# A change to a kernel

A Trainium2 kernel in raw Bass. Each change is traced through the code before it is run; then its result is given, and at the end why.

## The inputs

From the reference program:

~~~python
D_MODEL = 1024
BATCH = 1
SEQ = 256
DEPTH = 2
DEC_BATCH = 8
DEC_SEQ = 16
PAST_LEN = 512
CHUNK = 64
Q_BLOCK = 128
HEAD_DIM = 64
H_SB = 6
H_FOX = 6
H_DSA = 6
MIX_W = 6 * 64
IDX_HEADS = 4
IDX_DIM = 64
TOPK_MAX = 256
N_BRANCH = 3
D_FF = 2816
ROPE_THETA = 10000.0
EPS = 1e-6
FFN_RES = 0.5
N_MOD = 9
N_NORM = 6
SPLIT_SIZES = (3 * MIX_W, 3 * MIX_W, H_FOX, 3 * MIX_W, IDX_HEADS * IDX_DIM, IDX_DIM, IDX_HEADS, N_BRANCH * D_MODEL)
N_IN = 9 * MIX_W + H_FOX + IDX_HEADS * IDX_DIM + IDX_DIM + IDX_HEADS + N_BRANCH * D_MODEL
kernel_name = 'hybrid_streaming_sb_fox_dsa_step'
_drawn_inputs = setup_inputs
def setup_inputs(seed: int = 0) -> dict:
    key = jax.random.key(seed)
    ks = jax.random.split(key, 21)
    def nrm(k, shape):
        return jax.random.normal(k, shape, dtype=jnp.float32)
    kv_sb = (DEPTH, DEC_BATCH, PAST_LEN, H_SB, HEAD_DIM)
    kv_fox = (DEPTH, DEC_BATCH, PAST_LEN, H_FOX, HEAD_DIM)
    kv_dsa = (DEPTH, DEC_BATCH, PAST_LEN, H_DSA, HEAD_DIM)
    return {
        'x_prompt': nrm(ks[0], (BATCH, SEQ, D_MODEL)),
        'x_sample': nrm(ks[1], (DEC_BATCH, DEC_SEQ, D_MODEL)),
        'cache_sb_k': nrm(ks[2], kv_sb),
        'cache_sb_v': nrm(ks[3], kv_sb),
        'cache_fox_k': nrm(ks[4], kv_fox),
        'cache_fox_v': nrm(ks[5], kv_fox),
        'cache_fox_logf': jax.nn.log_sigmoid(1.0 + 0.5 * nrm(ks[6], (DEPTH, DEC_BATCH, PAST_LEN, H_FOX))),
        'cache_dsa_k': nrm(ks[7], kv_dsa),
        'cache_dsa_v': nrm(ks[8], kv_dsa),
        'cache_dsa_kidx': nrm(ks[9], (DEPTH, DEC_BATCH, PAST_LEN, IDX_DIM)),
        'c_prompt': nrm(ks[10], (BATCH, D_MODEL)),
        'c_sample': nrm(ks[11], (DEC_BATCH, D_MODEL)),
        'norm_g': 1.0 + 0.05 * nrm(ks[12], (DEPTH, N_NORM, D_MODEL)),
        'w_ada': nrm(ks[13], (DEPTH, D_MODEL, N_MOD * D_MODEL)) * (0.5 * D_MODEL ** -0.5),
        'b_ada': 0.02 * nrm(ks[14], (DEPTH, N_MOD * D_MODEL)),
        'ffn_w_in': nrm(ks[15], (DEPTH, 2, D_MODEL, 2 * D_FF)) * D_MODEL ** -0.5,
        'ffn_w_out': nrm(ks[16], (DEPTH, 2, D_FF, D_MODEL)) * D_FF ** -0.5,
        'w_in': nrm(ks[17], (DEPTH, D_MODEL, N_IN)) * D_MODEL ** -0.5,
        'b_forget': 1.0 + 0.1 * nrm(ks[18], (DEPTH, H_FOX)),
        'w_branch': nrm(ks[19], (DEPTH, N_BRANCH, MIX_W, D_MODEL)) * MIX_W ** -0.5,
        'w_out': nrm(ks[20], (DEPTH, D_MODEL, D_MODEL)) * D_MODEL ** -0.5,
    }
def setup_inputs(seed=0):
    import zlib
    import numpy as np
    out = dict(_drawn_inputs(seed))
    spreads = {}
    factors = {}
    for name, (base, spread) in spreads.items():
        noise = np.random.default_rng([zlib.crc32(name.encode()), seed]).standard_normal(out[name].shape)
        drawn = base * np.exp(spread * noise) if base else spread * noise
        out[name] = __import__('jax').numpy.asarray(drawn.astype(out[name].dtype))
    for name, factor in factors.items():
        out[name] = (out[name] * factor).astype(out[name].dtype)
    return out
~~~

## The kernel

This version passes the check below. Parts that the changes do not touch are left out, as marked.

~~~python
import concourse.bass as bass
from concourse import mybir
from contextlib import ExitStack, contextmanager
ALU = mybir.AluOpType
ACT = mybir.ActivationFunctionType
AXX = mybir.AxisListType.X
F32 = mybir.dt.float32
P = 128
D = 1024
KD = D // P
NPROMPT = 256
NB = 8
NT = 16
NSAMPLE = NB * NT
T = NPROMPT + NSAMPLE
TT = T // P
DEPTH = 2
PAST = 512
KEYS = PAST + NT
PC = PAST // P
NH = 6
HD = 64
NPAIR = NH // 2
MIX = NH * HD
NBR = 3
SB, FOX, DSA = range(NBR)
IH = 4
FF = 2816
NFF = FF // P
NC = 9
NMOD = 9
EPS = 1e-6
SCALE = HD ** -0.5
TOPK_P = NPROMPT // 4
TOPK_S = KEYS // 4
NEG = -1e30
TAKEN = -3e38
COL_QKV = [0, 3 * MIX, 6 * MIX + NH]
COL_F = 6 * MIX
COL_IDX = 9 * MIX + NH
# ... lines 41 to 50 stand in the diff
U_IN = [N_ADA0, 0]
U_OUT = [U_IN[0] + N_IN, 0]
U_PROJ = U_OUT[0] + N_OUT
U_GATE = U_PROJ + N_PROJ
U_BRANCH = U_GATE + N_GATE
U_WOUT = U_BRANCH + N_BRANCH
U_IN[1] = U_WOUT + N_WOUT
U_OUT[1] = U_IN[1] + N_IN
UNITS = U_OUT[1] + N_OUT
assert UNITS % 2 == 0
Y_BASE = [0, 2 * KD, KD]
NSTEP = NB * NBR
assert TOPK_P % 8 == 0 and TOPK_S // 8 == 2 * NB
def program(nc, t):
    with ExitStack() as ctx:
        def sb(name, width):
            return ctx.enter_context(nc.sbuf_tensor(name, [P, width], F32))
        def sem(name):
            return ctx.enter_context(nc.semaphore(name))
        X = sb("X", KD * T)[:, :].rearrange("p (k t) -> p k t", k=KD)
        H = sb("H", KD * T)[:, :].rearrange("p (k t) -> p k t", k=KD)
        BIG = sb("BIG", 24 * T)
        QR = sb("QR", 12960)
        RING = sb("RING", 2 * 4096)
        QKTR = sb("QKT", NBR * 2 * NPAIR * NPROMPT)
        QKT = QKTR[:, :].rearrange("p (r i a t) -> p r i a t", r=NBR, i=2, a=NPAIR)
        QBLK = sb("QBLK", NBR * NPAIR * NB * 32)[:, :].rearrange(
            "p (r a b c) -> p r a b c", r=NBR, a=NPAIR, b=NB)
        OTR = sb("OT", NBR * NPAIR * T)
        OT = OTR[:, :].rearrange("p (g t) -> p g t", t=T)
        MOD = sb("MOD", NMOD * KD * NC)[:, :].rearrange("p (m c) -> p m c", c=NC)
        BGR = sb("BGR", P)
        BG = sb("BG", 120)
        MASKS = sb("MASKS", 3 * 2 * NPROMPT)[:, :].rearrange("p (r q k) -> p r q k", r=3, q=2)
        IDENT = sb("IDENT", P)
        ONES = sb("ONES", 32)
# ... lines 87 to 91 left out
        MFOX = sb("MFOX", NT)
# ... lines 93 to 119 left out
        GS, GX, LFC = qr(QX, KEYS), qr(QX + KEYS, KEYS), qr(QX + 2 * KEYS, PC * 48)
# ... lines 121 to 130 left out
        KIC = OTR[:, o:o + PC * NB * HD].rearrange("p (c w) -> p c w", c=PC); o += PC * NB * HD
# ... lines 132 to 143 left out
        KC = QKTR[:, 0:3 * PC * MIX].rearrange("p (s c w) -> p s c w", s=3, c=PC)
        VC = qr(3072, 3840).rearrange("p (s c w) -> p s c w", s=2, c=PC + 1)
# ... lines 146 to 158 left out
        PS = ctx.enter_context(nc.psum_tensor("PS", [P, 8, 512], F32))
        g_s = nc.dram_tensor("scr_g_sample", (NB * NH, KEYS), F32, kind="Internal").ap()
# ... lines 161 to 179 left out
        stored, nf_stored, kidx_stored = sem("stored"), sem("nf_stored"), sem("kidx_stored")
# ... lines 181 to 189 left out
        po_ready, po_copied = sem("ppo_ready"), sem("ppo_copied")
        k_full = [sem("k_full0"), sem("k_full1"), sem("k_full2")]
        v_full = [sem("v_full0"), sem("v_full1")]
        k_used, o_ready, o_free = sem("k_used"), sem("o_ready"), sem("o_free")
        pv_ready, ou_ready = sem("pv_ready"), sem("ou_ready")
# ... lines 195 to 199 left out
        gate_ready, gate_taken, gate_open = sem("gate_ready"), sem("gate_taken"), sem("gate_open")
# ... lines 201 to 203 left out
        def settle(eng):
            eng.sem_inc(settled, 1)
        @contextmanager
        def loop(eng, start, end):
            settle(eng)
            with eng.Fori(start, end) as i:
                yield i
        def chained(eng, chain):
            n = [0]
            def begin():
                settle(eng)
# ... lines 215 to 221 left out
        def sample_cols(ap):
            return ap[:, :, NPROMPT:T].rearrange("p k (b t) -> p k b t", b=NB)
# ... lines 224 to 228 left out
        def _(sp):
# ... lines 230 to 288 left out
            for l in range(DEPTH):
# ... lines 290 to 322 left out
                for c in range(PC):
                    sp.dma_start(LFC[:, c * 48:c * 48 + 48].rearrange("p (b h) -> p b h", b=NB),
                                 t["cache_fox_logf"][l][:, c * P:c * P + P, :].rearrange("b p h -> p b h")).then_inc(gc_full, 16)
                for c in range(PC):
                    sp.dma_start(KIC[:, c, :].rearrange("p (b d) -> p b d", b=NB),
# ... lines 328 to 332 left out
                for b in range(NB):
                    sp.dma_start(GS[b * NH:(b + 1) * NH, PAST:KEYS],
                                 t["o_fox_logf_s"][l, b].rearrange("t h -> h t"),
                                 allow_slow_non_contiguous=True).then_inc(gn_full, 16)
                sp.wait_ge(g_ready, l * 2 + 1)
                sp.dma_start(g_s, GX[0:48, :]).then_inc(g_stored, 16)
                sp.wait_ge(g_ready, l * 2 + 2)
                sp.dma_start(g_p, RSTD[0:NH, 0:NPROMPT]).then_inc(g_stored, 16)
                def gates(g):
                    u = U_GATE + g
                    sp.wait_ge(gate_ready, l * 24 + 3 * (g - 1))
                    load(u, by_k(u, w, COL_GATE + g * MIX, MIX))
                for g in range(2, 4):
                    gates(g)
                sp.wait_ge(g_stored, l * 32 + 32)
                sp.wait_ge(is_done, l + 1)
                sp.dma_start(GB, g_p.rearrange("(o h) k -> o h k", o=1).to_broadcast([P, NH, NPROMPT])).then_inc(gb_full, 16)
                gates(4)
                gates(5)
                sp.wait_ge(stored, l * 208 + 208)
                settle(sp)
                sp.wait_ge(s_ready, l * 6 + 6)
                settle(sp)
                def load_keys(s):
                    r, b = divmod(s, NB)
                    ck = t[("cache_sb_k", "cache_fox_k", "cache_dsa_k")[r]]
                    sp.wait_ge(k_used, l * NSTEP + s + 1)
                    settle(sp)
                    sp.dma_start(KC[:, s % 3, :, :],
                                 ck[l, b].rearrange("(c p) h d -> p c (h d)", p=P)).then_inc(k_full[s % 3], 16)
                def load_bias(s):
                    r, b = divmod(s, NB)
                    if r != SB:
                        sp.wait_ge(zs_ready, l * NSTEP + s + 1)
                        settle(sp)
                    for h in range(NH):
                        if r == FOX:
                            sp.dma_start(BX[s % 2][h * NT:(h + 1) * NT, :],
                                         g_s[b * NH + h:b * NH + h + 1, :].to_broadcast([NT, KEYS])).then_inc(bx_full[s % 2], 16)
# ... lines 372 to 401 stand in the diff
                for i in range(N_BRANCH):
                    u = U_BRANCH + i
                    if i < 2:
                        sp.wait_ge(gate_ready, l * 24 + 21 + 3 * i)
                        sp.wait_ge(msk_stored, l * 16 + 16)
                    else:
                        sp.wait_ge(br_ready, l * 24 + 6 * (i - 1))
                    load(u, by_k(u, w, i * 256, 256, k=9))
                w = t["w_out"][l].rearrange("(k p) n -> p k n", p=P)
                for i in range(N_WOUT):
                    u = U_WOUT + i
                    sp.wait_ge(br_ready, l * 24 + 18 + 6 * i)
                    load(u, by_k(u, w, i * 512, 512))
                swiglu_weights(l, 1, [lambda: sp.wait_ge(y_ready, l * 24 + Y_BASE[2] + 4),
                                      lambda: sp.wait_ge(y_ready, l * 24 + Y_BASE[2] + 8)])
        @block.tensor
        def _(pe):
            def full(l, u0, more=0):
                pe.wait_ge(slot_full[u0 % 2], l * (16 * UNITS) + more * 32 + 32 * (u0 // 2 + 1))
            pe.wait_ge(in_x, 32)
            pe.wait_ge(in_k, 80)
            for g in range(6):
                pe.wait_ge(xt_free, g + 1)
                for j in range(4):
                    k, tt = 4 * (g % 2) + j, g // 2
                    mm = pe.transpose(PS[:, g % 2, j * P:(j + 1) * P],
                                      qr(tt * 1024 + k * P, P), IDENT[:, :])
                mm.then_inc(xt_ready, 1)
            pe.wait_ge(c_ready, 1)
            for k in range(KD):
                mm = pe.transpose(PS[:, 2, k * NC:(k + 1) * NC], BIG[0:NC, 3 * D + k * P:3 * D + (k + 1) * P], IDENT[0:NC, 0:NC])
            mm.then_inc(ct_ready, 1)
            pe.wait_ge(x_turned, 1)
            pe.wait_ge(c_silu, 1)
            def mean_square(l, n):
# ... lines 437 to 510 left out
                                mm.then_inc(y_ready, 1)
                        if half == 0:
                            mm.then_inc(half_used, 1)
            for l in range(DEPTH):
                mean_square(l, 0)
                pe.wait_ge(bg_full, l * 32 + 32)
                pe.transpose(PS[:, 7, 0:120], BGR[0:120, :], IDENT[0:120, 0:120]).then_inc(bg_ready, 1)
                for a in range(N_ADA0):
                    full(l, a)
                    ada_unit(l, a, ring(a % 2, KD, 512))
                    ada_turned(l, a)
                swiglu_in(l, 0)
                swiglu_out(l, 0)
                pe.wait_ge(ada_full, l * 384 + 384)
                ada_unit(l, N_ADA - 1, ADA)
                mean_square(l, 1)
                ada_turned(l, N_ADA - 1)
                mean_square(l, 2)
                for i in range(N_PROJ):
                    full(l, U_PROJ + i)
                    width = MIX if i < 9 else NIDX + NH
                    w = ring((U_PROJ + i) % 2, KD, width)
                    for tt in range(TT):
                        pe.wait_ge(p_free, l * 30 + (3 * i + tt + 1))
                        for k in range(KD):
                            if i == 0 and tt == 0:
                                h_is_ready(l, 1, k)
                            mm = pe.matmul(PS[:, tt, 0:width], H[:, k, tt * P:(tt + 1) * P], w[:, k, :],
                                           start=(k == 0), stop=(k == KD - 1))
                        mm.then_inc(p_ready, 1)
                pe.wait_ge(p_free, l * 30 + 30 + 3)
                pe.wait_ge(gc_full, l * 64 + 64)
                pe.wait_ge(logf_ready, l + 1)
                settle(pe)
                for c in range(PC):
                    pe.transpose(PS[0:48, 5, c * P:(c + 1) * P], LFC[:, c * 48:c * 48 + 48], IDENT[:, :])
                for tt in range(2):
                    mm = pe.transpose(PS[0:NH, 6, tt * P:(tt + 1) * P], LF[:, 0, tt, :], IDENT[:, :])
                mm.then_inc(gt_ready, 1)
                def gate_tile(n, bank):
                    u = U_GATE + n // 3
                    if n % 3 == 0:
                        full(l, u)
                    if n >= 2:
                        pe.wait_ge(gate_taken, l * 24 + n - (1 if n < GATES else 0))
                    w = ring(u % 2, KD, MIX)
                    for k in range(KD):
                        mm = pe.matmul(PS[:, bank, 0:T], w[:, k, (n % 3) * P:(n % 3 + 1) * P], H[:, k, :],
                                       start=(k == 0), stop=(k == KD - 1))
                    mm.then_inc(gate_ready, 1)
                for n in range(GATES):
                    gate_tile(n, n % 2)
                pe.wait_ge(rope_done, l + 1)
                n = 0
                for r in range(NBR):
                    for tt in range(TT):
                        for i in range(2):
                            pe.wait_ge(qk_free, l * 18 + (n + 1))
                            for a in range(NPAIR):
                                mm = pe.transpose(PS[:, 3 + n % 2, a * P:(a + 1) * P],
# ... lines 571 to 576 stand in the diff
                    pe.wait_ge(it_free, l * 8 + (tt + 1))
# ... lines 578 to 583 stand in the diff
                mm.then_inc(it_ready, 1)
                pe.wait_ge(it_free, l * 8 + 4)
                pe.transpose(PS[:, 6, 0:P], KI2[:, 2, :], IDENT[:, :]).then_inc(it_ready, 1)
                pe.wait_ge(ki_full, l * 64 + 64)
                for bp in range(4):
                    pe.wait_ge(it_free, l * 8 + (5 + bp))
                    for c in range(PC):
# ... lines 591 to 597 stand in the diff
                        s = slice(64 * (h % 2), 64 * (h % 2) + 64)
                        mm = pe.matmul(PS[:, 2 * qt + h % 2, (h // 2) * 256:(h // 2) * 256 + 256],
                                       QIT[s, h // 2, qt * P:(qt + 1) * P], KITP[s, :], start=True, stop=True)
                    mm.then_inc(is_ready, 1)
                def prompt_scores(it):
                    r, qt = it // 2, it % 2
                    if it:
                        pe.wait_ge(z_taken, l * 6 + it)
                    for h in range(NH):
                        s = slice(64 * (h % 2), 64 * (h % 2) + 64)
                        mm = pe.matmul(PS[:, 2 * (h % 2) + h // 4, (h // 2 % 2) * 256:(h // 2 % 2) * 256 + 256],
                                       QKT[s, r, 0, h // 2, qt * P:(qt + 1) * P], QKT[s, r, 1, h // 2, :],
                                       start=True, stop=True)
                    mm.then_inc(s_ready, 1)
                pe.wait_ge(it_free, l * 8 + 10)
                for h in range(IH):
                    if h >= 2:
                        pe.wait_ge(relu_ready, l * 6 + (h + 1))
                    for half in range(2):
                        for bp in range(4):
                            mm = pe.matmul(PS[:, 4 + 2 * (h % 2) + half, 0:264], QIP[:, h, bp * P:(bp + 1) * P],
                                           KIT[:, bp, half * 264:(half + 1) * 264], start=(bp == 0), stop=(bp == 3))
                    mm.then_inc(is_ready, 1)
# ... lines 621 to 630 stand in the diff
                    for g in range(3):
                        n = 3 * it + g
                        if n >= 2:
                            pe.wait_ge(pt_copied, l * 18 + (n - 1))
                        for j in range(4):
                            mm = pe.transpose(PS[:, 5 + n % 2, j * P:(j + 1) * P],
                                              EP[:, 2 * g + j // 2, (j % 2) * P:(j % 2 + 1) * P], IDENT[:, :])
                        mm.then_inc(pt_ready, 1)
                    if it + 2 < 6:
                        prompt_scores(it + 2)
                    if it:
                        pe.wait_ge(po_copied, l * 6 + it)
                    pe.wait_ge(pt_copied, l * 18 + (3 * it + 3))
                    for h in range(NH):
                        for kt in range(2):
                            mm = pe.matmul(PS[64 * (h % 2):64 * (h % 2) + 64, 7, (h // 2) * P:(h // 2 + 1) * P],
                                           VT[:, r, kt, h * HD:(h + 1) * HD],
                                           PTP[:, (h % 2) * NPAIR + h // 2, kt, :],
# ... lines 649 to 655 stand in the diff
                    pe.wait_ge(kt_free, l * NSTEP + s + 1)
                    for a in range(NPAIR):
                        for c in range(PC):
                            mm = pe.transpose(PS[:, a, c * P:(c + 1) * P], KC[:, s % 3, c, a * P:(a + 1) * P], IDENT[:, :])
                    mm.then_inc(kt_ready, 1)
                def output(s):
                    pe.wait_ge(ou_ready, l * NSTEP + s + 2)
                    settle(pe)
                    pe.transpose(PS[:, 7, P:P + 96], OU[0:96, :], IDENT[0:96, 0:96]).then_inc(o_ready, 1)
                def turn_probs(s):
                    if s < NB:
                        pe.wait_ge(ps_ready, l * NB + s + 1)
                    else:
                        pe.wait_ge(es_ready, l * NSTEP + s + 1)
                    pe.wait_ge(st_copied, l * NSTEP + s)
                    for c in range(PC):
                        pe.transpose(PS[:, 6, c * 96:(c + 1) * 96], ES[s % 2][0:96, c * P:(c + 1) * P], IDENT[0:96, 0:96])
                    pe.transpose(PS[0:NT, 6, 384:480], ES[s % 2][0:96, PAST:KEYS], IDENT[0:96, 0:96]).then_inc(st_ready, 1)
                def values(s):
                    pe.wait_ge(v_full[s % 2], l * (NSTEP * 16) + 32 * (s // 2 + 1))
                    pe.wait_ge(ou_ready, l * NSTEP + s + 1)
                    pe.wait_ge(o_free, l * NSTEP + s + 1)
                    pe.wait_ge(st_copied, l * NSTEP + s + 1)
                    for c in range(PC + 1):
                        n = P if c < PC else NT
                        for a in range(NPAIR):
                            mm = pe.matmul(PS[32 * a:32 * a + 32, 7, 0:P], PTS[0:n, c, a * 32:(a + 1) * 32],
                                           VC[0:n, s % 2, c, a * P:(a + 1) * P], start=(c == 0), stop=(c == PC))
                    mm.then_inc(pv_ready, 1)
                def step(s):
                    pe.wait_ge(kt_free, l * NSTEP + s + 2)
                    pe.wait_ge(qc_ready, l * NSTEP + s + 1)
                    pe.wait_ge(zs_ready, l * NSTEP + s + 2)
                    for half in range(2):
                        for a in range(NPAIR):
                            mm = pe.matmul(PS[32 * a:32 * a + 32, 4 + half, 0:264], QC[:, s % 2, a * 32:(a + 1) * 32],
                                           KT[s % 2][:, a, half * 264:(half + 1) * 264], start=True, stop=True)
                    mm.then_inc(ss_ready, 1)
                    if s >= 2:
                        output(s - 2)
                    if s >= 1:
                        turn_probs(s - 1)
                    if s + 2 < NSTEP:
                        turn(s + 2)
                    if s in GATE_STEP:
                        gate_tile(GATE_STEP[s], 3)
                    if s >= 1:
                        values(s - 1)
                turn(0)
                turn(1)
                for s in range(NSTEP):
                    step(s)
                output(NSTEP - 2)
                turn_probs(NSTEP - 1)
                values(NSTEP - 1)
                output(NSTEP - 1)
                pe.wait_ge(o_free, l * 24 + 24 + 1)
                for i in range(N_BRANCH):
                    full(l, U_BRANCH + i)
                    w = ring((U_BRANCH + i) % 2, 9, 256)
                    for m in range(2):
                        for n in range(NBR):
                            pe.wait_ge(br_free, l * 24 + (6 * i + 3 * m + n + 1))
                            for k in range(NPAIR):
                                mm = pe.matmul(PS[:, n, 0:T], w[:, 3 * n + k, m * P:(m + 1) * P], OT[:, 3 * n + k, :],
                                               start=(k == 0), stop=(k == NPAIR - 1))
                            mm.then_inc(br_ready, 1)
                pe.wait_ge(mg_ready, l * 8 + 8)
                for i in range(N_WOUT):
                    full(l, U_WOUT + i)
                    w = ring((U_WOUT + i) % 2, KD, 512)
                    for m in range(4):
                        pe.wait_ge(y_free, l * 24 + (Y_BASE[2] + 4 * i + m + 1))
                        for k in range(KD):
                            mm = pe.matmul(PS[:, m % 2, 0:T], w[:, k, m * P:(m + 1) * P], MG[:, k, :],
                                           start=(k == 0), stop=(k == KD - 1))
                        mm.then_inc(y_ready, 1)
                mean_square(l, 3)
                mean_square(l, 4)
                swiglu_in(l, 1)
                swiglu_out(l, 1)
                mean_square(l, 5)
            pe.wait_ge(x_ready, 8 + 48)
            for g in range(6):
                pe.wait_ge(xt_free, 6 + g + 1)
# ... lines 741 to 745 left out
        def _(act):
# ... lines 747 to 793 left out
            for l in range(DEPTH):
# ... lines 795 to 821 left out
                act.wait_ge(logf_ready, l + 1)
                act.dma_start(t["o_fox_logf_s"][l].rearrange("b t h -> (b t) h"), LF[:, 0, 2, :]).then_inc(nf_stored, 16)
                act.dma_start(t["o_fox_logf_p"][l].rearrange("o (t p) h -> p (o t) h", p=P), LF[:, 0, 0:2, :]).then_inc(stored, 16)
                act.wait_ge(gt_ready, l + 1)
                begin()
                link(A(GS[0:48, 0:PAST], PS[0:48, 5, :], ACT.Copy))
                A(VAR[0:NH, 0:NPROMPT], PS[0:NH, 6, 0:NPROMPT], ACT.Copy).then_inc(gt_copied, 1)
                def take_gate(n, bank):
                    act.wait_ge(gate_ready, l * 24 + (n + 1))
                    A(G[:, n, :], PS[:, bank, 0:T], ACT.Copy).then_inc(gate_taken, 1)
                act.wait_ge(p_free, l * 30 + 33)
                for name, r, src in (("sb_k", SB, QK), ("sb_v", SB, VT), ("fox_k", FOX, QK), ("fox_v", FOX, VT),
                                     ("dsa_v", DSA, VT), ("dsa_k", DSA, QK)):
                    if name == "dsa_k":
                        for n in range(GATES):
                            take_gate(n, n % 2)
                        act.wait_ge(rope_done, l + 1)
                    cols = slice(0, MIX) if src is VT else slice(MIX, 2 * MIX)
                    act.dma_start(t[f"o_{name}_p"][l].rearrange("o (t p) h d -> p (o t) (h d)", p=P),
                                  src[:, r, 0:2, cols]).then_inc(stored, 16)
                    act.dma_start(t[f"o_{name}_s"][l].rearrange("b t h d -> (b t) (h d)"), src[:, r, 2, cols]).then_inc(stored, 16)
                act.dma_start(t["o_dsa_kidx_p"][l].rearrange("o (t p) d -> p (o t) d", p=P), IDX[:, 0:2, IH * HD:IH * HD + HD]).then_inc(kidx_stored, 16)
                act.dma_start(t["o_dsa_kidx_s"][l].rearrange("b t d -> (b t) d"), IDX[:, 2, IH * HD:IH * HD + HD]).then_inc(kidx_stored, 16)
                n = 0
                for r in range(NBR):
                    for tt in range(TT):
                        for i in range(2):
                            act.wait_ge(qk_ready, l * 18 + (n + 1))
                            src = PS[:, 3 + n % 2, 0:MIX].rearrange("p (a t) -> p a t", a=NPAIR)
                            if tt < 2:
                                A(QKT[:, r, i, :, tt * P:(tt + 1) * P], src, ACT.Copy).then_inc(qk_free, 1)
                            elif i:
                                A(KNT[r], src, ACT.Copy).then_inc(qk_free, 1)
                            else:
                                src = src.rearrange("p a (b t) -> p a b t", b=NB)
                                begin()
# ... lines 858 to 869 stand in the diff
                    s = slice(64 * par, 64 * par + 64)
                    for h in range(IH):
                        dst = QIP[s, h, :].rearrange("p (i c) -> p i c", c=160)[:, :, NT * par:NT * par + NT]
                        src = PS[s, 5, h * P:(h + 1) * P].rearrange("p (i z t) -> p i z t", z=2, t=NT)[:, :, par, :]
                        ins = A(dst, src, ACT.Copy)
                        if par == 0 or h < IH - 1:
                            link(ins)
                ins.then_inc(it_free, 1)
                act.wait_ge(it_ready, l * 8 + 4)
                begin()
                src = PS[:, 6, 0:P].rearrange("p (i z t) -> p i z t", z=2, t=NT)
                link(A(KIT[0:64, :, PAST:KEYS], src[0:64, :, 0, :], ACT.Copy))
                A(KIT[64:128, :, PAST:KEYS], src[64:128, :, 1, :], ACT.Copy).then_inc(it_free, 1)
                for bp in range(4):
                    act.wait_ge(it_ready, l * 8 + (5 + bp))
                    A(KIT[:, bp, 0:PAST], PS[:, 5 + bp % 2, :], ACT.Copy).then_inc(it_free, 1)
                for n in range(6):
                    act.wait_ge(is_ready, l * 6 + (n + 1))
                    act.wait_ge(relu_free, l * 6 + (n + 1))
                    if n < 2:
                        A(RL.rearrange("p (h k) -> p h k", h=IH), PS[:, 2 * n:2 * n + 2, :].rearrange("p b (h k) -> p (b h) k", h=2),
                          ACT.Relu, scale=1 / 16).then_inc(relu_ready, 1)
                    else:
                        A(RL[:, 0:KEYS].rearrange("p (s k) -> p s k", s=2), PS[:, 4 + 2 * (n % 2):6 + 2 * (n % 2), 0:264],
                          ACT.Relu, scale=1 / 16).then_inc(relu_ready, 1)
                def exponentials(it):
                    r = it // 2
                    z = ZP[it % 2]
                    p = 24 * (it % 2)
                    begin()
                    act.wait_ge(z_ready, l * 6 + (it + 1))
                    if r == SB:
                        for i in range(2):
                            link(A(LP[:, i * NPAIR:(i + 1) * NPAIR, :], z[i], ACT.Sigmoid, scale=-1.0))
                        for i in range(2):
                            ins = A(EP[:, i * NPAIR:(i + 1) * NPAIR, :], z[i], ACT.Sigmoid)
                            if i == 0:
                                link(ins)
                    else:
                        for h in range(NH):
                            ins = A(EP[:, h, :], z[h // NPAIR][:, h % NPAIR, :], ACT.Exp, bias=ST[:, p + h:p + h + 1],
                                    accum_out=ST[:, p + 8 + h:p + 9 + h])
# ... lines 912 to 922 stand in the diff
                          ACT.Copy).then_inc(pt_copied, 1)
                    if it + 1 < 6:
                        exponentials(it + 1)
# ... lines 926 to 931 stand in the diff
                    act.sem_inc(k_used, 1)
                    link(A(KT[s % 2][:, :, 0:PAST], PS[:, 0:NPAIR, :], ACT.Copy))
                    A(KT[s % 2][:, :, PAST:KEYS], KNT[r][:, :, b * NT:(b + 1) * NT], ACT.Copy).then_inc(kt_free, 1)
                def step(s):
                    e = ES[s % 2]
                    p = s % 2
                    begin()
                    act.wait_ge(zs_ready, l * NSTEP + s + 3)
                    if s < NB:
                        link(A(LS[0:96, :], ZS[0:96, :], ACT.Sigmoid, scale=-1.0))
                        A(e[0:96, :], ZS[0:96, :], ACT.Sigmoid).then_inc(es_ready, 1)
# ... lines 943 to 952 stand in the diff
                for s in range(NSTEP):
                    step(s)
                act.wait_ge(gate_taken, l * 24 + 24)
                for m in range(KD):
                    g = G[:, m::KD, :]
                    A(g, g, ACT.Sigmoid).then_inc(gate_open, 1)
                take_y(l, 1, Y_BASE[2])
                rstd(l, 3)
                squares_of_x(l, 2)
                rstd(l, 4)
                shift_prompt(l, 2)
                swiglu_in(l, 1)
                take_y(l, 2, Y_BASE[1])
                rstd(l, 5)
            for g in range(6):
                act.wait_ge(xt_ready, 6 + g + 1)
                k0, tt = 4 * (g % 2), g // 2
                A(qr(tt * 1024 + k0 * P, 512), PS[:, g % 2, :], ACT.Copy).then_inc(xt_free, 1)
            act.wait_ge(xt_free, 2 + 12)
            act.dma_start(t["o_y_p"].rearrange("o (t p) d -> p (o t) d", p=P), qr(0, 2048).rearrange("p (t d) -> p t d", t=2)).then_inc(out_stored, 16)
            act.dma_start(t["o_y_s"].rearrange("b t d -> (b t) d"), qr(2048, 1024)).then_inc(out_stored, 16)
            act.wait_ge(out_stored, 32)
        @block.vector
        def _(dve):
            begin, link = chained(dve, vch)
            V = nc.vector
            for s, n in ((xt_free, 2), (gu_free, 2), (y_free, 2), (mod_free, 1), (bg_free, 1), (p_free, 3), (qk_free, 2),
                         (it_free, 2), (relu_free, 1), (o_free, 1), (kt_free, 1), (pv_ready, 2), (ou_ready, 1), (br_free, 3),
                         (k_used, 3), (zs_ready, 2)):
                dve.sem_inc(s, n)
            begin()
            link(V.memset(ONES[:, :], 1.0))
            link(V.memset(MEAN[:, :], 1 / 32))
            link(V.memset(EPSC[:, :], EPS))
            link(V.memset(ZERO[:, :], 0.0))
# ... lines 988 to 1000 left out
            def per_sample(m):
                return MOD[:, m:m + KD, 1:NC][..., None].to_broadcast([P, KD, NB, NT])
            def pre_norm(l, n, i):
# ... lines 1004 to 1010 left out
                settle(dve)
                begin()
                for k in range(KD + 1):
                    if k < KD:
                        V.tensor_tensor(H[:, k, :], H[:, k, :], RSTD[:, :], ALU.mult).then_inc(vch, 1)
                    if k:
                        dve.wait_ge(vch, k)
                        hs = H[:, k - 1, NPROMPT:T].rearrange("p (b t) -> p b t", b=NB)
                        V.tensor_tensor(hs, hs, per_sample(m)[:, k - 1], ALU.add).then_inc(hs_ready, 1)
            def scale_y(l, i, base):
                for k in range(KD):
                    dve.wait_ge(y_free, l * 24 + (base + k + 1 + 2))
                    ys = Y[:, k, NPROMPT:T].rearrange("p (b t) -> p b t", b=NB)
# ... lines 1024 to 1085 left out
            for l in range(DEPTH):
# ... lines 1087 to 1126 left out
                dve.wait_ge(stored, l * 208 + 208)
# ... lines 1128 to 1217 left out
                dve.wait_ge(po_copied, l * 6 + 6)
                def output(s):
                    r, b = divmod(s, NB)
                    dve.wait_ge(o_ready, l * NSTEP + s + 1)
                    src = PS[:, 7, P:P + 96].rearrange("p (a c) -> p a c", a=NPAIR)
                    o = OT[:, 3 * r:3 * r + 3, b * NT + NPROMPT:(b + 1) * NT + NPROMPT]
                    V.tensor_copy(o[0:64], src[0:64, :, 0:NT])
                    V.tensor_copy(o[64:128], src[64:128, :, NT:2 * NT]).then_inc(o_free, 1)
                def turned_probs(s):
                    dve.wait_ge(st_ready, l * NSTEP + s + 1)
                    V.tensor_copy(PTS[:, 0:PC, :], PS[:, 6, 0:384].rearrange("p (c q) -> p c q", q=96))
                    V.tensor_copy(PTS[0:NT, PC, :], PS[0:NT, 6, 384:480]).then_inc(st_copied, 1)
                def output_rows(s):
                    p = s % 2
                    dve.wait_ge(pv_ready, l * NSTEP + s + 3)
                    if s < NB:
# ... lines 1234 to 1237 left out
                def queries(s):
                    r, b = divmod(s, NB)
# ... lines 1240 to 1246 left out
                def step(s):
                    r = s // NB
# ... lines 1249 to 1251 left out
                    dve.wait_ge(ss_ready, l * NSTEP + s + 1)
                    if r != SB:
                        dve.wait_ge(bx_full[s % 2], l * (NB * 96) + ((s - NB) // 2 + 1) * 96)
# ... lines 1255 to 1268 left out
                    if s + 1 < NSTEP:
                        queries(s + 1)
                    if r == SB:
                        dve.wait_ge(es_ready, l * NSTEP + s + 1)
                        link(reverse_product(ZS[0:96, 0:KEYS - 1], LS[0:96, 1:KEYS], ZERO[0:96, 1:KEYS]))
                        V.tensor_tensor(e[0:96, 0:KEYS - 1], e[0:96, 0:KEYS - 1], ZS[0:96, 0:KEYS - 1], ALU.mult).then_inc(ps_ready, 1)
                    if s in ROUND_S:
                        choose_some(sum(n for i, n in ROUND_S.items() if i < s), ROUND_S[s])
                    if s == max(ROUND_S):
# ... lines 1278 to 1280 left out
                    if r == SB:
                        dve.wait_ge(ps_ready, l * NB + s + 1)
                    else:
                        dve.wait_ge(es_ready, l * NSTEP + s + 1)
                begin()
                queries(0)
                for s in range(NSTEP):
                    step(s)
                begin()
                output(NSTEP - 2)
                turned_probs(NSTEP - 1)
                output_rows(NSTEP - 1)
                output(NSTEP - 1)
# ... lines 1294 to 1314 left out
_INS = ["x_prompt", "x_sample", "cache_sb_k", "cache_sb_v", "cache_fox_k", "cache_fox_v", "cache_fox_logf",
        "cache_dsa_k", "cache_dsa_v", "cache_dsa_kidx", "c_prompt", "c_sample", "norm_g", "w_ada", "b_ada",
        "ffn_w_in", "ffn_w_out", "w_in", "b_forget", "w_branch", "w_out"]
_P, _S = (DEPTH, 1, NPROMPT), (DEPTH, NB, NT)
_STATE = [("sb_k", (NH, HD)), ("sb_v", (NH, HD)), ("fox_k", (NH, HD)), ("fox_v", (NH, HD)), ("fox_logf", (NH,)),
          ("dsa_k", (NH, HD)), ("dsa_v", (NH, HD)), ("dsa_kidx", (HD,))]
_OUTS = ([("o_y_p", (1, NPROMPT, D)), ("o_y_s", (NB, NT, D))]
         + [(f"o_{n}_p", _P + s) for n, s in _STATE] + [(f"o_{n}_s", _S + s) for n, s in _STATE])
def shape_constants():
# ... lines 1324 to 1327 left out
    pos = np.concatenate([np.arange(NPROMPT), np.tile(PAST + np.arange(NT), NB)]).astype(np.float32)
# ... lines 1329 to 1331 left out
    tq = np.tile(np.arange(NT), NH)[:, None]
    tk = np.arange(NT)[None, :]
    bsb = np.zeros((NH * NT, KEYS))
# ... lines 1335 to 1353 left out
~~~

## The check

Each version is built for the chip and then run in the instruction-level simulator with its race detector on. The run must end, and the outputs must be finite and agree with the reference within bounds. A version can fail by a data race, a semaphore race, a deadlock, NaN or inf, wrong values, a read of memory that it has not written, or a refusal by the build. The simulator fills memory that was never written with NaN and refuses most reads of bytes that still belong to an earlier tile. The race detector takes semaphore waits and drains, with what follows from them, as order. Queue order serves between TensorE's matmuls and transposes, except in the row-tile case below; on another engine it does not order a compute instruction's write after an earlier compute instruction's read, whatever the distance. It also counts as data races, when nothing orders them, two engines on one PSUM bank and 32-partition quadrant, reads included; two matmuls from different row tiles of one tiling mode into one bank and quadrant; and two Pool instructions in which different Q7 cores both read or both write the same 16 partitions, the cores being counted from each operand's start partition. A wait on an engine's compute instruction covers its earlier compute instructions. Most reads of SBUF or PSUM bytes last written under another tensor's name are refused, padding included.

## Change 1, to the kernel above

~~~diff
--- before.py
+++ after.py
@@ -41,10 +41,11 @@
 NIDX = IH * HD + HD + IH
 COL_GATE = COL_IDX + NIDX
 GATES = 6
-GATE_PROMPT = [GATES + 1 + it for it in range(6)]
-GATE_STEP = dict(zip((0, 1, 2, 4, 6, 8, 10, 12, 14, 16, 18), range(13, 24)))
+GATE_INDEX = [6, 7]
+GATE_PROMPT = [[8, 9, 10], [11, 12], [13], [14], [15], []]
+GATE_STEP = dict(zip((0, 1, 2, 3, 4, 6, 11, 17), range(16, 24)))
 ROUND_P = {0: 2, 2: 3, 3: 3}
-ROUND_S = {0: 2, 1: 2, 2: 2, 3: 1, 4: 2, 5: 1, 6: 2, 7: 1, 8: 2, 10: 2}
+ROUND_S = {0: 2, 1: 2, 2: 2, 3: 2, 4: 2, 6: 2, 8: 1, 9: 1, 10: 1, 11: 1, 12: 1}
 N_IN, N_OUT, N_PROJ, N_GATE, N_BRANCH, N_WOUT = 11, 8, 10, 8, 4, 2
 N_ADA = 18
 N_ADA0 = 6
@@ -372,30 +373,19 @@
                         if r == DSA:
                             sp.dma_start(BX[s % 2][h * NT:(h + 1) * NT, :],
                                          m_s[b * NT:(b + 1) * NT, :]).then_inc(bx_full[s % 2], 16)
-                def load_step(s):
-                    r, b = divmod(s, NB)
+                for s in range(3):
+                    load_keys(s)
+                gates(6)
+                for s in range(NSTEP):
                     if s == 2 * NB:
                         sp.wait_ge(msk_stored, l * 16 + 16)
                         settle(sp)
                     load_bias(s)
-                    if s + 2 < NSTEP:
-                        load_keys(s + 2)
-                    cv = t[("cache_sb_v", "cache_fox_v", "cache_dsa_v")[r]]
-                    nv = t[("o_sb_v_s", "o_fox_v_s", "o_dsa_v_s")[r]]
-                    sp.wait_ge(pv_ready, l * NSTEP + s + 1)
-                    settle(sp)
-                    sp.dma_start(VC[:, s % 2, 0:PC, :],
-                                 cv[l, b].rearrange("(c p) h d -> p c (h d)", p=P)).then_inc(v_full[s % 2], 16)
-                    sp.dma_start(VC[0:NT, s % 2, PC, :], nv[l, b].rearrange("t h d -> t (h d)")).then_inc(v_full[s % 2], 16)
-                load_keys(0)
-                load_keys(1)
-                sp.wait_ge(po_copied, l * 6 + 6)
-                settle(sp)
-                for s in range(NSTEP):
-                    load_step(s)
-                    if s in (2, 7):
-                        gates(6 + s // 7)
-                    if s == NB + 4:
+                    if s + 3 < NSTEP:
+                        load_keys(s + 3)
+                    if s == 4:
+                        gates(7)
+                    if s == max(ROUND_S) + 2:
                         sp.wait_ge(msk_ready, l * 3 + 3)
                         sp.dma_start(m_s, WKS).then_inc(msk_stored, 16)
                 w = t["w_branch"][l].rearrange("n (k p) d -> p (n k) d", p=P)
@@ -571,6 +561,7 @@
                                                   QK[:, r, tt, i * MIX + a * P:i * MIX + (a + 1) * P], IDENT[:, :])
                             mm.then_inc(qk_ready, 1)
                             n += 1
+                gate_tile(GATE_INDEX[0], 0)
                 pe.wait_ge(dup_ready, l + 1)
                 pe.wait_ge(gt_copied, l + 1)
                 for tt in range(2):
@@ -578,6 +569,7 @@
                     for a in range(2):
                         pe.transpose(PS[:, 5 + tt, a * P:(a + 1) * P], IDX[:, tt, a * P:(a + 1) * P], IDENT[:, :])
                     pe.transpose(PS[:, 5 + tt, 2 * P:3 * P], KI2[:, tt, :], IDENT[:, :]).then_inc(it_ready, 1)
+                gate_tile(GATE_INDEX[1], 1)
                 pe.wait_ge(it_free, l * 8 + 3)
                 for h in range(IH):
                     mm = pe.transpose(PS[:, 5, h * P:(h + 1) * P], QI2[:, h, :], IDENT[:, :])
@@ -591,7 +583,7 @@
                         mm = pe.transpose(PS[:, 5 + bp % 2, c * P:(c + 1) * P], KIC[:, c, bp * P:(bp + 1) * P], IDENT[:, :])
                     mm.then_inc(it_ready, 1)
                 pe.wait_ge(qk_free, l * 18 + 20)
-                pe.wait_ge(gate_taken, l * 24 + GATES)
+                pe.wait_ge(gate_taken, l * 24 + GATE_INDEX[-1] + 1)
                 pe.wait_ge(it_free, l * 8 + 4)
                 for qt in range(2):
                     for h in range(IH):
@@ -621,10 +613,11 @@
                     if h == 2:
                         prompt_scores(0)
                 pe.wait_ge(relu_ready, l * 6 + 5)
-                gate_tile(GATES, 4)
+                gate_tile(GATE_PROMPT[0][0], 4)
                 prompt_scores(1)
-                gate_tile(GATE_PROMPT[0], 4)
                 pe.wait_ge(relu_ready, l * 6 + 6)
+                for i, n in enumerate(GATE_PROMPT[0][1:]):
+                    gate_tile(n, 4 + i)
                 for it in range(6):
                     r = it // 2
                     pe.wait_ge(p_done, l * 6 + (it + 1))
@@ -649,7 +642,8 @@
                                            start=(kt == 0), stop=(kt == 1))
                     mm.then_inc(po_ready, 1)
                     if it + 1 < 6:
-                        gate_tile(GATE_PROMPT[it + 1], 4)
+                        for i, n in enumerate(GATE_PROMPT[it + 1]):
+                            gate_tile(n, (4, 5)[i])
                 pe.wait_ge(po_copied, l * 6 + 6)
                 def turn(s):
                     pe.wait_ge(k_full[s % 3], l * (NSTEP // 3 * 16) + 16 * (s // 3 + 1))
@@ -858,12 +852,14 @@
                                 link(A(QBLK[0:64, r, :, :, 0:NT], src[0:64], ACT.Copy))
                                 A(QBLK[64:128, r, :, :, NT:2 * NT], src[64:128], ACT.Copy).then_inc(qk_free, 1)
                             n += 1
+                take_gate(GATE_INDEX[0], 0)
                 act.wait_ge(qip_zero, l + 1)
                 for tt in range(2):
                     act.wait_ge(it_ready, l * 8 + (tt + 1))
                     begin()
                     link(A(QIT[:, :, tt * P:(tt + 1) * P], PS[:, 5 + tt, 0:2 * P].rearrange("p (a t) -> p a t", a=2), ACT.Copy))
                     A(KITP[:, tt * P:(tt + 1) * P], PS[:, 5 + tt, 2 * P:3 * P], ACT.Copy).then_inc(it_free, 1)
+                take_gate(GATE_INDEX[1], 1)
                 act.wait_ge(it_ready, l * 8 + 3)
                 begin()
                 for par in range(2):
@@ -912,11 +908,12 @@
                             if h < NH - 1:
                                 link(ins)
                     ins.then_inc(e_ready, 1)
-                take_gate(GATES, 4)
+                take_gate(GATE_PROMPT[0][0], 4)
                 exponentials(0)
+                for i, n in enumerate(GATE_PROMPT[0][1:]):
+                    take_gate(n, 4 + i)
                 for it in range(6):
                     r = it // 2
-                    take_gate(GATE_PROMPT[it], 4)
                     for g in range(3):
                         act.wait_ge(pt_ready, l * 18 + (3 * it + g + 1))
                         A(PTP[:, 2 * g:2 * g + 2, :, :], PS[:, 5 + (3 * it + g) % 2, :].rearrange("p (h k q) -> p h k q", h=2, k=2),
@@ -926,6 +923,18 @@
                     act.wait_ge(po_ready, l * 6 + (it + 1))
                     A(OT[:, 3 * r:3 * r + 3, (it % 2) * P:(it % 2 + 1) * P],
                       PS[:, 7, 0:MIX].rearrange("p (a q) -> p a q", a=NPAIR), ACT.Copy).then_inc(po_copied, 1)
+                    if it + 1 < 6:
+                        for i, n in enumerate(GATE_PROMPT[it + 1]):
+                            take_gate(n, (4, 5)[i])
+                def load_values(s):
+                    r, b = divmod(s, NB)
+                    cv = t[("cache_sb_v", "cache_fox_v", "cache_dsa_v")[r]]
+                    nv = t[("o_sb_v_s", "o_fox_v_s", "o_dsa_v_s")[r]]
+                    act.wait_ge(pv_ready, l * NSTEP + s + 1)
+                    settle(act)
+                    act.dma_start(VC[:, s % 2, 0:PC, :],
+                                  cv[l, b].rearrange("(c p) h d -> p c (h d)", p=P)).then_inc(v_full[s % 2], 16)
+                    act.dma_start(VC[0:NT, s % 2, PC, :], nv[l, b].rearrange("t h d -> t (h d)")).then_inc(v_full[s % 2], 16)
                 def turned_keys(s):
                     r, b = divmod(s, NB)
                     act.wait_ge(kt_ready, l * NSTEP + s + 1)
@@ -943,10 +952,16 @@
                     else:
                         A(e[0:96, :], ZS[0:96, :], ACT.Exp, bias=ST[0:96, p:p + 1],
                           accum_out=ST[0:96, 8 + p:9 + p]).then_inc(es_ready, 1)
+                    if s >= 1 and s + 1 < NSTEP:
+                        load_values(s + 1)
                     if s + 2 < NSTEP:
                         turned_keys(s + 2)
                     if s in GATE_STEP:
                         take_gate(GATE_STEP[s], 3)
+                act.wait_ge(po_copied, l * 6 + 6)
+                act.wait_ge(stored, l * 208 + 208)
+                for s in range(2):
+                    load_values(s)
                 begin()
                 turned_keys(0)
                 turned_keys(1)
~~~

### Trace

1. Hunks in order.
 - Constants: `GATE_INDEX=[6,7]`; `GATE_PROMPT` becomes lists of tiles 8 to 15; `GATE_STEP` covers 16 to 23; `ROUND_S` is respread, with its maximum at 12.
 - Sync engine: `load_keys` runs three ahead (KC, `k_used`, `k_full`). The `po_copied` wait and the V loads leave. `gates(6)` and `gates(7)` move, and the mask store goes to s=14.
 - TensorE: tile 6 in bank 0 after the QK transposes; tile 7 in bank 1 after the index transposes. The wait before the index scores becomes `gate_taken` 8.
 - TensorE: tile 8 in bank 4, then tiles 9 and 10 in banks 4 and 5.
 - TensorE: after each `it`, zero to two tiles in banks 4 and 5.
 - ScalarE: matching `take_gate` calls for tiles 6 and 7, for the prompt, and after each `po_copied`.
 - ScalarE: new `load_values` (VC, `v_full`, `pv_ready`), called in `step` and twice before it.

2. Tile and round totals. Tiles: 0-5, 6-7, then 8,9,10 | 11,12 | 13 | 14 | 15, then 16 to 23 at steps 0,1,2,3,4,6,11,17. That makes 24, each once and ascending. Rounds: old 2+2+2+1+2+1+2+1+2+2 = 17; new six twos and five ones = 17. Both agree.

3. Gate weights. `gates(g)` waits for `gate_ready` 3(g-1), so unit g-2 is consumed before its slot is refilled.
 - `gates(4)` needs 9 (tile 8) and is used at tile 12. `gates(5)` needs 12 and is used at tile 15.
 - `gates(6)` needs 15 (tiles through 14) and is used at tile 18, step 2.
 - `gates(7)` at s=4 needs 18 (tile 17, step 1) and is used at tile 21, step 6. By then the Sync engine has passed `load_keys(7)`, which needs `k_used` 8, from `turned_keys(4)` in ScalarE step 2. No cycle.
 - Tile 6 now needs unit 2 before the index transposes, and `gates(2)` sits behind both `g_ready` waits. The VectorE lines that raise `g_ready` are left out, so this stays open.

4. Keys. `load_keys(0..2)` need `k_used` 1, 2, 3, and the initial increment is 3. Does slot 2, QKTR[3072:4608], still hold the third branch's QKT? `sp.wait_ge(s_ready, l * 6 + 6)` comes after the last score matmul that reads it. `load_keys(3)` needs 4, raised in `turned_keys(0)` after `kt_ready` 1. At the end, `load_keys(23)` is issued at s=20 and needs 24, from `turned_keys(20)` in ScalarE step 18. Closed.

5. Values. ScalarE waits for `po_copied` 6 and `stored` 208 (13 DMAs of 16) before loading s=0 and 1, which keeps the old guards for VC's memory and for the DRAM reads. In step 1, `load_values(2)` needs `pv_ready` 3, the initial 2 plus `values(0)`. TensorE reaches `values(0)` in its step 1 after `turn(3)`, which needs `kt_free` 4, the initial 1 plus `turned_keys(0..2)`. All three are done by ScalarE step 0. Tile 17 needs `gate_taken` 17, also from step 0. Later steps repeat this shape. An ACT-issued DMA is legal. Closed.

6. Mask. VectorE finishes the rounds in step 12; the store is issued at s=14 after `msk_ready`, and `s == 2 * NB` waits for `msk_stored`. The biases through step 14 are issued before that wait, so step 12 is not held up. Closed for the printed lines.

7. Banks 0 and 1, tiles 6 and 7. Tile 6 waits for `gate_taken` 6, so tiles 4 and 5 have been read. Tile 7 waits for 7. The index scores then write banks 0 to 3 after `gate_taken` 8. ScalarE takes tile 6 before its index copies and tile 7 after two of them. TensorE's next wait is for `it_free` 3, and each engine's order matches the other's. Closed.

8. Bank 4, tile 8. Index head h=2 wrote banks 4 and 5. `relu_ready` 5 follows n=4, which read `PS[:, 4 + 2 * (n % 2):6 + 2 * (n % 2), 0:264]`, banks 4 and 5. Both are free. Tile 9 in bank 4 waits for `gate_taken` 9, after tile 8's copy. Closed.

9. Bank 5, tile 10. `gate_tile(n, 4 + i)` with i=1 gives bank 5, and its wait is `gate_taken` 10, tile 9's copy. The reader is `take_gate(10, 5)`: `A(G[:, n, :], PS[:, bank, 0:T], ACT.Copy)`, placed after `exponentials(0)` and `take_gate(9, 4)`. What does TensorE write to bank 5 next? In it=0, g=0, n=0: `pe.transpose(PS[:, 5 + n % 2, ...])`, bank 5, columns 0 to 511, over the tile's 0 to 383. Which wait puts that after ScalarE's read?
 - `if n >= 2` skips the `pt_copied` wait at n=0.
 - The only wait is `pe.wait_ge(p_done, l * 6 + 1)`. The diff's hunk ends on that line and the `for g` loop follows directly.
 - `p_done` is VectorE's product for it=0. Its ScalarE input is EP, announced by `ins.then_inc(e_ready, 1)` at the end of `exponentials(0)`, before either `take_gate` of this pair. A wait on `e_ready` covers earlier ScalarE instructions, not the later read of bank 5.
 - The first TensorE wait that would cover tile 10's copy is `pt_copied` 1 at n=2, or `gate_taken` 11 at tile 11. Both follow the n=0 transposes.

10. Could an unseen VectorE wait supply the order? It would have to wait on `gate_taken` or on a later ScalarE signal before `p_done` 1. After the copy, ScalarE's next printed work waits for `pt_ready` 1, raised by the very transposes in question. Only a VectorE wait on `gate_taken` 11 could help, and no printed line shows one. The accesses are a TensorE write and a ScalarE read of the same bank and quadrants, which the Trainium skill's PSUM page names as a collision that the chip does not arbitrate.

11. Does it recur? After it=0, tile 12 goes to bank 5. Writing it is safe: `pt_copied` 3 covers n=2, and `gate_taken` 12 is waited for. ScalarE reads it after `po_copied` 1. In it=1, n=4 transposes into bank 5 after `pt_copied` 3 and `p_done` 2. `exponentials(1)` ran inside ScalarE's it=0 body, before tiles 11 and 12 were taken, so neither wait covers `take_gate(12, 5)`. This is a second hole of the same kind. Tiles 13, 14 and 15 use bank 4, which the transposes never touch.

12. Is there a stall before this? Tile 10 needs tile 9's copy, which needs `exponentials(0)` and `z_ready` 1. That rests on `s_ready` 1, raised by `prompt_scores(0)` long before. No cycle shows.

13. Ranking. The first fault met is tile 10's read in bank 5 against the n=0 transposes, in layer 0; it is unordered whatever the timing. Tile 12 against n=4 comes next. The unseen `g_ready` placement is only a possibility of deadlock. The forecast is a data race on PSUM bank 5 between ScalarE's gate copy and TensorE's probability transposes.

Verdict before the run: it fails with a data race (chance of passing: 5 in 100).

### Result

The version failed with a data race.

~~~text
PsumBankConflict: PSUM bank conflict (core 0): Activation READ(PS) and the earlier PE WRITE(PS) both use PSUM bank 5, partitions 0-31, and nothing orders them: the earlier instruction is PE instruction #1653 and engine Activation is only synchronized with PE instructions through #1649.
Prior Instruction I-2573 :  PE Matmult out=[dt.float32@PS_set+2944:[[4096, 128], [1, 128]]] in=[dt.float32@IDENT_set:[[128, 128], [1, 128]], dt.float32@QR_set+1920:[[12960, 128], [1, 128]]] start_tensor_calc=True stop_tensor_calc=True is_transpose=True tile_size=(128, 128) tile_position=(0, 0)  update:S[ppt_ready]++1
Current Instruction I-8523 : ACT Activation wait:S[gate_ready]>=11 out=[dt.float32@BIG_set+3840:[[9216, 128], [1, 384]]] in=[dt.float32@PS_set+2560:[[4096, 128], [1, 384]], 0, 1, 0] func=ActivationFunctionType.Copy  update:S[gate_taken]++1
~~~

## Trying a fix

Step 9 found it: PE #1653, `update:S[ppt_ready]++1`, is the n=0 transpose group's last write, and Activation's read waiting for `gate_ready` 11 is tile 10's copy, both on bank 5. Step 11's tile 12 against n=4 is the same slip. TensorE must wait for `gate_taken` 11 and 13.

~~~diff
--- before.py
+++ after.py
@@ -622,4 +622,6 @@
                     r = it // 2
                     pe.wait_ge(p_done, l * 6 + (it + 1))
+                    if len(GATE_PROMPT[it]) > 1:
+                        pe.wait_ge(gate_taken, l * 24 + GATE_PROMPT[it][-1] + 1)
                     for g in range(3):
                         n = 3 * it + g
~~~

The new wait is for `gate_taken` 11 at it=0 and 13 at it=1, so both bank 5 copies finish before the transposes. ScalarE takes tiles 10 and 12 before it waits for the `pt_ready` that those transposes raise, so no cycle appears. Tiles 13 to 15 stay in bank 4. What remains is a fault the first one hid, most likely in `load_values`, whose move to ScalarE may have lost an order given by left-out Sync lines. Chance of passing: 77 in 100.

The patched version passed the check.

The run confirms that the two waits close the race and bring in no deadlock; it was not run on a chip. The patch cures the fault and keeps every tile in its bank. At it=1 the wait also holds n=3, which writes bank 6, and could stand just before n=4. The wait for 13 was not tested alone. The forecast's worry about `load_values` guessed at left-out lines; the check found no fault there.

## Why change 1 failed

The rule is the check's: two engines on one PSUM bank and 32-partition quadrant need an order, whichever columns they touch. A wait on an engine's compute instruction covers that engine's earlier compute instructions, not its later reads. Before the change the prompt tiles used only bank 4, which these transposes never touch.

A chip is at risk too (not run): transposes j=0 to 2 overwrite the tile's columns 0 to 383, and the Trainium skill's PSUM page says that simultaneous access to one bank and quadrant raises an error and corrupts reads.

The trace in hindsight. Step 9 decided it and holds. Step 10's doubt about an unseen VectorE wait on `gate_taken` is settled by the message, which finds no order. Step 3's open `g_ready` question rested on left-out lines; the patched version keeps that placement and ran to the end, so it does not deadlock. Step 11's second hole, tile 12 against n=4, follows from the printed TensorE and ScalarE lines, but the VectorE lines behind `p_done` 2 are left out and the message does not name it; the patched version closes it with the wait for `gate_taken` 13. The closures of steps 4 to 6, for keys, values and mask, agree with the passing run.

To carry over. When a change puts a tile in a PSUM bank that a later loop also writes, check the loop's first trips, where a guard such as `if n >= 2` skips the wait. Check also that the producer's wait covers the other engine's read of the new tile, not only its earlier work.
